# A change to a kernel

A Trainium2 kernel in Tile. Each change is traced through the code before it is run; then its result is given, and at the end why.

## The inputs

From the reference program:

~~~python
D_MODEL = 2048
BATCH = 1
SEQ = 512
DEPTH = 1
D_MIX = D_MODEL
D_A = D_MIX // 2
D_B = D_MIX - D_A
N_HEADS_A = 8
HD_A = D_A // N_HEADS_A
N_GROUPS_B = 8
CHUNK = 128
CONV_W = 3
EMB_DIM = 33
N_BANDS = (EMB_DIM - 1) // 2
FILTER_ORDER = 64
DECAY_TARGET = 1e-2
FAST_DECAY_PCT = 0.3
SLOW_DECAY_PCT = 1.5
D_FF = 5504
D_IN = 2 * D_A + 3 * D_B
EPS = 1e-6
kernel_name = "hybrid_sgu_hyena_convglu_encoder"
_first_inputs = setup_inputs
_narrow_inputs = setup_inputs
~~~

The reference program's inputs, by name, type and shape:

~~~text
x: float32 [1, 512, 2048]
norm1_g: float32 [1, 2048]
w_in: float32 [1, 2048, 5120]
sgu_norm_g: float32 [1, 1024]
sgu_w: float32 [1, 8, 128, 128]
sgu_b: float32 [1, 8, 128]
hy_conv_w: float32 [1, 3, 3072]
hy_conv_b: float32 [1, 3072]
hy_f_w1: float32 [1, 33, 64]
hy_f_b1: float32 [1, 64]
hy_f_w2: float32 [1, 64, 64]
hy_f_b2: float32 [1, 64]
hy_f_w3: float32 [1, 64, 64]
hy_f_b3: float32 [1, 64]
hy_f_freq: float32 [1, 64]
hy_f_wout: float32 [1, 64, 2048]
hy_d_skip: float32 [1, 1024]
outnorm_a_g: float32 [1, 1024]
outnorm_b_g: float32 [1, 1024]
w_out: float32 [1, 2048, 2048]
norm2_g: float32 [1, 2048]
ffn_w_up: float32 [1, 2048, 11008]
ffn_dw_w: float32 [1, 3, 5504]
ffn_dw_b: float32 [1, 5504]
ffn_w_down: float32 [1, 5504, 2048]
final_g: float32 [2048]
~~~

## The kernel

This version passes the check below.

~~~python
import math
from contextlib import ExitStack
from itertools import chain
import numpy as np
import concourse.bass as bass
import concourse.tile as tile
from concourse import mybir
from concourse.masks import make_identity
from concourse._compat import with_exitstack
F32 = mybir.dt.float32
F32R = mybir.dt.float32r
AF = mybir.ActivationFunctionType
ALU = mybir.AluOpType
P = 128
D = 2048
L = 512
NT = L // P
KD = D // P
DA = 1024
CB = 1024
DFF = 5504
NFF = DFF // P
EMB = 33
FO = 64
EPS = 1e-6
NH = 8
CC = 256
NCC = CB // CC
TWO_PI = 2.0 * math.pi
C1 = 6.28125
C2 = float(np.float32(np.float32((TWO_PI - C1) * 2.0**20).round() / 2.0**20))
C3 = float(np.float32(TWO_PI - C1 - C2))
MAGIC = 1.5 * 2.0**23
PI_F = 3.1415925
@with_exitstack
def encoder_kernel(ctx: ExitStack, tc: tile.TileContext, a: dict, out: bass.AP):
    nc = tc.nc
    ACT, DVE, POOL, PE, SP = nc.scalar, nc.vector, nc.gpsimd, nc.tensor, nc.sync
    def f32(ap):
        return ap.bitcast(F32)
    def pool(name, side=None, space=None, stack=None):
        kw = dict(name=name, bufs=1, reuse_waits="tile")
        if side:
            kw["side"] = side
        if space:
            kw["space"] = space
        return (stack or ctx).enter_context(tc.tile_pool(**kw))
    psum = pool("psum", space=bass.MemoryType.PSUM)
    def bank(name):
        return psum.tile([P, 512], F32, tag="mm", name=name, bufs=4)
    def sbank(name):
        return psum.tile([P, 512], F32, tag="sd", name=name, bufs=4)
    const = pool("const")
    wp = pool("wp")
    dram = pool("dram", space=bass.MemoryType.DRAM)
    w_in, w_out = a["w_in"][0], a["w_out"][0]
    w_up, w_dn = a["ffn_w_up"][0], a["ffn_w_down"][0]
    groups = [(j, min(4, NFF - j)) for j in range(0, NFF, 4)]
    last = len(groups) - 1
    plan = []
    def plan_proj(src, c0, nf):
        plan.extend((src, k0, 2, c0, nf * P) for k0 in range(0, KD, 2))
    def plan_down(gi):
        j0, nf = groups[gi]
        for q in range(4):
            plan.extend((w_dn, j0 + k0, min(2, nf - k0), q * 512, 512) for k0 in range(0, nf, 2))
    ffn_order = []
    for gi in range(last):
        ffn_order.append(("gate", gi))
        if gi:
            ffn_order.append(("down", gi - 1))
        ffn_order.append(("value", gi))
    ffn_order += [("gate", last), ("value", last), ("down", last - 1)]
    for c0 in (0, 512, DA, DA + 512):
        plan_proj(w_in, c0, 4)
    for g in range(2):
        plan_proj(w_in, 3 * CB + g * 512, 4)
        plan_proj(w_in, 4 * CB + g * 512, 4)
    for g in range(2):
        plan_proj(w_in, 2 * CB + g * 512, 4)
    on_pool = set()
    for half in range(2):
        for q in range(4):
            plan.extend((w_out, half * 8 + k0, 2, q * 512, 512) for k0 in range(0, 8, 2))
    for kind, gi in ffn_order:
        if kind == "down":
            plan_down(gi)
        else:
            plan_proj(w_up, (0 if kind == "gate" else DFF) + groups[gi][0] * P, groups[gi][1])
    raws, split_units = {}, {}
    st_ = {"dma": 0, "split": 0, "use": 0}
    def load_raw(key):
        src, k0, nk, c0, n = key
        raw = wp.tile([P, 2, 512], F32, tag="raw", name="raw", bufs=3)
        rows = src[k0 * P : (k0 + nk) * P, c0 : c0 + n].rearrange("(k p) c -> p k c", p=P)
        if st_["dma"] == 0:
            for k in range(nk):
                SP.dma_start(raw[:, k : k + 1, :n], rows[:, k : k + 1, :])
        else:
            SP.dma_start(raw[:, :nk, :n], rows)
        return raw
    def exact_pair(hi, lo, src, eng=DVE):
        ACT.copy(hi, src)
        eng.tensor_tensor(lo, src, f32(hi), ALU.subtract)
    def dma_to(n):
        while st_["dma"] < min(n, len(plan)):
            raws[st_["dma"]] = load_raw(plan[st_["dma"]])
            st_["dma"] += 1
    def split_to(n):
        while st_["split"] < min(n, len(plan)):
            i = st_["split"]
            dma_to(i + 1)
            _, _, nk, _, n_ = plan[i]
            raw = raws.pop(i)
            hi = wp.tile([P, 2, 512], F32R, tag="hi", name="hi", bufs=3)
            lo = wp.tile([P, 2, 512], F32R, tag="lo", name="lo", bufs=3)
            if i == 0:
                for k in range(nk):
                    exact_pair(hi[:, k, :n_], lo[:, k, :n_], raw[:, k, :n_])
            else:
                eng = POOL if i in on_pool else DVE
                exact_pair(hi[:, :nk, :n_], lo[:, :nk, :n_], raw[:, :nk, :n_], eng)
            split_units[i] = (hi, lo)
            st_["split"] += 1
    def next_unit(key):
        i = st_["use"]
        assert plan[i][1:] == key[1:] and plan[i][0] is key[0], (i, key)
        split_to(i + 3)
        dma_to(i + 4)
        st_["use"] += 1
        return split_units.pop(i)
    def drain(gen):
        for _ in gen:
            pass
    def mm3(o, ah, al, bh, bl, start, stop):
        PE.matmul(o, ah, bh, start=start, stop=False)
        PE.matmul(o, ah, bl, start=False, stop=False)
        PE.matmul(o, al, bh, start=False, stop=stop)
    right = ExitStack()
    Apool = pool("A", side="right", stack=right)
    hH = Apool.tile([P, KD, L], F32R, name="hH")
    hL = Apool.tile([P, KD, L], F32R, name="hL")
    xs = ExitStack()
    xpool = pool("x", side="right", stack=xs)
    NCOL = a["cols"].shape[1]
    cols1 = const.tile([P, KD + 4], F32, name="cols1")
    ACT.dma_start(cols1, a["cols"][:, : KD + 4])
    fcol = cols1[:, KD:]
    cols = const.tile([P, NCOL], F32, name="cols")
    def col(name, i):
        if name == "norm1":
            return cols1[:, i : i + 1]
        o = COLS[name][0]
        return cols[:, o + i : o + i + 1]
    xq = [xpool.tile([P, 4, L], F32, tag="xq", name="xq", bufs=4) for _ in range(4)]
    def load_x(k, n):
        SP.dma_start(xq[k // 4][:, k % 4 : k % 4 + n, :], a["xT"][:, k : k + n, :])
    load_x(0, 1)
    dma_to(1)
    load_x(1, 1)
    load_x(2, 2)
    dma_to(2)
    load_x(4, 2)
    load_x(6, 2)
    dma_to(3)
    for q in (2, 3):
        load_x(4 * q, 4)
    ident = const.tile([P, P], F32, name="ident")
    make_identity(nc, ident)
    ones = const.tile([P, P], F32, name="ones")
    DVE.memset(ones, 1.0)
    nhalf = const.tile([P, 1], F32, name="nhalf")
    DVE.memset(nhalf, -0.5)
    early = const.tile([P, 1], F32, name="early")
    ACT.activation(early, nhalf, AF.Square)
    left = ExitStack()
    ylp = pool("yl", stack=left)
    def yl(name, dt=F32):
        return ylp.tile([P, L], dt, tag="yl", name=name, bufs=8)
    def rsqrt(r, ss, n):
        DVE.tensor_scalar(r, ss, 1.0 / n, EPS, ALU.mult, ALU.add)
        POOL.tensor_tensor(r, r, nhalf.broadcast_to(list(r.shape)), ALU.pow)
    def rms_col(acc, n, name):
        nt = acc.shape[-1] // P
        o = sbank("mc")
        for t in range(nt):
            PE.matmul(o[:, t : t + 1], acc[:, t * P : (t + 1) * P], ones[:, 0:1], start=True, stop=True)
        r = const.tile([P, NT], F32, tag="rc", name=name, bufs=3)
        rsqrt(r[:, :nt], o[:, :nt], n)
        return r
    def row_of(r, name, nt=NT):
        o = sbank("mr")
        for t in range(nt):
            PE.matmul(o[:, t * P : (t + 1) * P], r[:, t : t + 1].broadcast_to([P, P]), ident, start=True, stop=True)
        row = const.tile([P, L], F32, tag="rb", name=name, bufs=2)
        ACT.copy(row[:, : nt * P], o[:, : nt * P])
        return row
    def square_into(acc, src, tmp, first, eng=None):
        if first:
            ACT.activation(acc, src, AF.Square)
        else:
            ACT.activation(tmp, src, AF.Square)
            (eng or POOL).tensor_tensor(acc, acc, tmp, ALU.add)
    def split_scaled(h, l, src, g):
        ACT.activation(h, src, AF.Copy, scale=g)
        DVE.scalar_tensor_tensor(l, src, g, f32(h), ALU.mult, ALU.subtract)
    acc1 = const.tile([P, L], F32, tag="acc", name="acc1", bufs=1)
    def split_x(k, n):
        for k in range(k, k + n):
            split_scaled(hH[:, k, :], hL[:, k, :], xq[k // 4][:, k % 4, :], col("norm1", k))
    def square_x(k, n):
        for k in range(k, k + n):
            sq = xpool.tile([P, L], F32, tag="sq", name="sq", bufs=4)
            square_into(acc1, xq[k // 4][:, k % 4, :], sq, k == 0)
    khat_d = dram.tile([NCC, P, 4 * 2 * CC], F32, name="khat_d")
    rl1 = const.tile([P, CB // P], F32, name="rl1")
    fs = ExitStack()
    fm = pool("mlp", stack=fs)
    zw = fm.tile([EMB, L + FO], F32, name="zw")
    ACT.dma_start(zw, a["zw"])
    zT, fw1 = zw[:, :L], zw[:, L:]
    fw2 = fm.tile([FO, 3 * FO], F32, name="fw2")
    ACT.dma_start(fw2, a["fw2"])
    hcur = [zT]
    def mlp_mm(i):
        hp = sbank("hp")
        n = FO if i < 2 else P
        w = (fw1, fw2[:, :FO], fw2[:, FO:])[i]
        PE.matmul(hp[:n, :], w, hcur[-1], start=True, stop=True)
        return hp[:n, :]
    def mlp_sin(hp, i):
        n_ = hp.shape[0]
        s = fm.tile([P, L], F32, tag="s", name="s", bufs=1)[:n_, :]
        DVE.tensor_scalar(s, hp, fcol[:n_, i : i + 1], fcol[:n_, 3:4], ALU.add, ALU.mult)
        n = fm.tile([P, L], F32, tag="n", name="n", bufs=1)[:n_, :]
        DVE.tensor_scalar(n, s, 1.0 / TWO_PI, MAGIC, ALU.mult, ALU.add)
        DVE.tensor_scalar(n, n, MAGIC, None, ALU.subtract)
        for c in (C1, C2, C3):
            DVE.scalar_tensor_tensor(s, n, -c, s, ALU.mult, ALU.add)
        DVE.tensor_scalar(s, s, PI_F, -PI_F, ALU.min, ALU.max)
        h = fm.tile([P, L], F32, tag="h", name="h", bufs=1)[:n_, :]
        ACT.activation(h, s, AF.Sin)
        hcur.append(h)
    h3 = fm.tile([P, L], F32R, name="h3")
    h0 = fm.tile([P, P], F32R, name="h0")
    def mlp_out():
        h = hcur[-1]
        t = fm.tile([P, L], F32R, name="h3t")
        ACT.copy(t, h)
        ACT.copy(h3[:FO, :], h[:FO, :])
        DVE.tensor_tensor(h3[FO:, :], h[FO:, :], f32(t[FO:, :]), ALU.subtract)
        DVE.tensor_copy(h0, f32(h3[:, :P]))
        DVE.tensor_scalar(h0[:, 0:1], f32(h0[:, 0:1]), 0.0, None, ALU.mult)
    def load_pair(H, Lo, raw, src, eng=ACT):
        eng.dma_start(raw, src)
        return lambda: exact_pair(H, Lo, raw)
    def forward_mm(cs, tab, rH, rL):
        Hs, Ls = tab
        res = []
        for half in range(2):
            o = sbank("fw")
            ov = o.rearrange("p (m c) -> p m c", m=2)
            for m in range(2):
                r = 2 * half + m
                mm3(ov[:, m, :], Hs[:, r, cs, :], Ls[:, r, cs, :], rH[:, r, :], rL[:, r, :], True, True)
            res.append(o)
        return res
    def butterfly(G, U, T):
        DVE.tensor_tensor(G[:, 0, :, 0, :], U[:, :, 0, :], U[:, :, 1, :], ALU.add)
        DVE.tensor_tensor(G[:, 1, :, 0, :], U[:, :, 0, :], U[:, :, 1, :], ALU.subtract)
        DVE.tensor_tensor(G[:, 0, 0, 1, :], T[:, 0, 0, :], T[:, 1, 1, :], ALU.subtract)
        DVE.tensor_tensor(G[:, 0, 1, 1, :], T[:, 1, 0, :], T[:, 0, 1, :], ALU.add)
        DVE.tensor_tensor(G[:, 1, 0, 1, :], T[:, 0, 0, :], T[:, 1, 1, :], ALU.add)
        DVE.tensor_tensor(G[:, 1, 1, 1, :], T[:, 1, 0, :], T[:, 0, 1, :], ALU.subtract)
    tabH = fm.tile([P, 4, 2, P], F32R, name="tabH")
    tabL = fm.tile([P, 4, 2, P], F32R, name="tabL")
    tab_pair = load_pair(tabH, tabL, fm.tile([P, 4, 2, P], F32, name="traw"), a["fwd"], SP)
    SP.dma_start(cols, a["cols"])
    def filter_pieces(tab):
        fp = fm
        def load(c):
            wr = fp.tile([P, 2, CC], F32, tag="wr", name="wr", bufs=2)
            ACT.dma_start(wr, a["wout"][:, :, c * CC : (c + 1) * CC])
            win = fp.tile([P, NT, CC], F32, tag="win", name="win", bufs=1)
            ACT.dma_start(win, a["win"][:, :, c * CC : (c + 1) * CC])
            return wr, win
        def split_w(wr):
            wH = fp.tile([P, 2, CC], F32R, tag="wH", name="wH", bufs=1)
            wL = fp.tile([FO, 2, CC], F32R, tag="wL", name="wL", bufs=1)
            ACT.copy(wH, wr)
            DVE.tensor_tensor(wL, wr[:FO], f32(wH[:FO]), ALU.subtract)
            return wH, wL
        def norm(c, ab):
            lp = sbank("lp")
            for i in range(2):
                PE.matmul(lp[:, i : i + 1], ab[:, i * P : (i + 1) * P], ones[:, 0:1], start=True, stop=True)
            rr = rl1[:, 2 * c : 2 * c + 2]
            DVE.tensor_scalar(rr, lp[:, 0:2], EPS, None, ALU.add)
            DVE.reciprocal(rr, rr)
            DVE.tensor_scalar(rr, rr, 1.0 / 512.0, None, ALU.mult)
        wr, win = load(0)
        yield
        wH, wL = split_w(wr)
        ab = None
        yield
        fp = pool("filt", stack=fs)
        for c in range(NCC):
            hh = []
            for d in range(2):
                h = fp.tile([P, NT, CC], F32, tag=f"h{d}", name=f"h{d}", bufs=1)
                for half in range(2):
                    o = sbank("fh")
                    ov = o.rearrange("p (m c) -> p m c", m=2)
                    for m in range(2):
                        tt = half * 2 + m
                        lh = h0 if d == 1 and tt == 0 else h3[:, tt * P : (tt + 1) * P]
                        PE.matmul(ov[:, m, :], lh, wH[:, d, :], start=True, stop=False)
                        PE.matmul(ov[:, m, :], lh[:FO], wL[:, d, :], start=False, stop=True)
                    hs = slice(half * 2, half * 2 + 2)
                    DVE.tensor_tensor(h[:, hs, :], ov, win[:, hs, :], ALU.mult)
                hh.append(h)
            if c + 1 < NCC:
                fp, keep_fp = fm, fp
                wr, win = load(c + 1)
                fp = keep_fp
            kout = fp.tile([P, 2, 2, 2, CC], F32, tag="kh", name="kh", bufs=1)
            U = fp.tile([P, 2, 2, CC], F32, tag="U", name="U", bufs=1)
            T = fp.tile([P, 2, 2, CC], F32, tag="T", name="T", bufs=1)
            def part(op):
                s = fp.tile([P, NT, CC], F32, tag="t", name="ksum", bufs=2)
                POOL.tensor_tensor(s, hh[0], hh[1], op)
                sH = fp.tile([P, NT, CC], F32R, tag="kH", name="kH", bufs=1)
                sL = fp.tile([P, NT, CC], F32R, tag="kL", name="kL", bufs=1)
                exact_pair(sH, sL, s)
                return sH, sL
            def combine(cs, b):
                od = fp.tile([P, 512], F32, tag="od", name="od", bufs=1)
                ACT.copy(od, b[1])
                DVE.tensor_tensor(U[:, cs].rearrange("p m c -> p (m c)"), b[0], od, ALU.add)
                DVE.tensor_tensor(T[:, cs, 0, :], b[0][:, :CC], od[:, :CC], ALU.subtract)
            def turned(cs, tab, rH, rL):
                for o, r in zip(xs_, (1, 3)):
                    mm3(o[:, cs * CC : (cs + 1) * CC], tab[0][:, r, cs, :], tab[1][:, r, cs, :],
                        rH[:, r, :], rL[:, r, :], True, True)
            pr = part(ALU.add)
            yield
            if c:
                norm(c - 1, ab)
            yield
            yield
            b0 = forward_mm(0, tab, *pr)
            xs_ = [sbank("fx") for _ in range(2)]
            turned(1, tab, *pr)
            yield
            combine(0, b0)
            pr = part(ALU.subtract)
            if c + 1 < NCC:
                fp, keep_fp = fm, fp
                wH, wL = split_w(wr)
                fp = keep_fp
            yield
            yield
            turned(0, tab, *pr)
            b1 = forward_mm(1, tab, *pr)
            mag = []
            for d in range(2):
                m = fp.tile([P, NT, CC], F32, tag="t", name="mag", bufs=2)
                ACT.activation(m, hh[d], AF.Abs)
                mag.append(m)
            yield
            od = fp.tile([P, 512], F32, tag="od", name="od", bufs=1)
            ACT.copy(od, xs_[1])
            DVE.tensor_tensor(
                T[:, :, 1, :], xs_[0].rearrange("p (s c) -> p s c", s=2), od.rearrange("p (s c) -> p s c", s=2),
                ALU.subtract,
            )
            combine(1, b1)
            POOL.tensor_tensor(mag[0], mag[0], mag[1], ALU.add)
            yield
            butterfly(kout, U, T)
            SP.dma_start(khat_d[c], kout.rearrange("p i s m c -> p (i s m c)"))
            ab = fp.tile([P, CC], F32, tag="ab", name="ab", bufs=1)
            DVE.tensor_reduce(ab, mag[0].rearrange("p t c -> p c t"), mybir.AxisListType.X, ALU.add)
        yield
        norm(NCC - 1, ab)
    def projA(src, c0, nf, done, rhs=None):
        ps = [bank("pa") for _ in range(nf)]
        for k0 in range(0, KD, 2):
            hi, lo = next_unit((src, k0, 2, c0, nf * P))
            for kk in range(2):
                k = k0 + kk
                bh, bl = rhs(k) if rhs else (hH[:, k, :], hL[:, k, :])
                for f in range(nf):
                    fs_ = slice(f * P, (f + 1) * P)
                    mm3(ps[f], hi[:, kk, fs_], lo[:, kk, fs_], bh, bl, k == 0, k == KD - 1)
                if k == KD - 1:
                    done(ps)
                yield
    au = []
    def gate_a(ps):
        es = []
        for o in ps:
            e = yl("au")
            DVE.tensor_tensor(e, o, r1, ALU.mult)
            es.append(e)
        for e in es:
            ACT.activation(e, e, AF.Gelu)
        au.extend(es)
    yps = []
    def ut(name, dt=F32, shape=None):
        return yps[0].tile(shape or [P, L], dt, tag="u", name=name, bufs=8)
    def xt(name, dt=F32, shape=None):
        return yps[0].tile(shape or [P, L], dt, tag="xb", name=name, bufs=8)
    gv = [[None] * 2 for _ in range(NT)]
    ssv = const.tile([P, NT, 2], F32, name="ssv")
    def projB(g):
        ps = [bank("pv") for _ in range(NT)]
        for k0 in range(0, KD, 2):
            hi, lo = next_unit((w_in, k0, 2, DA + g * 512, 512))
            for kk in range(2):
                k = k0 + kk
                for t in range(NT):
                    ts_ = slice(t * P, (t + 1) * P)
                    mm3(ps[t], hH[:, k, ts_], hL[:, k, ts_], hi[:, kk, :], lo[:, kk, :], k == 0, k == KD - 1)
                if k == KD - 1:
                    for t in range(NT):
                        gv[t][g] = ut("gv")
                        ACT.activation(gv[t][g], ps[t], AF.Gelu, scale=r1c[:, t : t + 1])
                    for t in range(NT):
                        sq = mp.tile([P, 512], F32, tag="t0", name="sq", bufs=3)
                        ACT.activation(sq, gv[t][g], AF.Square, accum_out=ssv[:, t, g : g + 1])
                yield
    hy = (lambda i: ("cw", i), lambda i: ("cw", 24 + i), lambda i: ("cw", 48 + i), lambda i: ("cb", i))
    ug, x0 = [], []
    def eo(ap):
        return ap.rearrange("p (r m) -> p m r", r=4)
    def pairs(ap):
        return ap.rearrange("p (m r) -> p m r", r=4)
    def conv3(pl, ps, r, names, fb, to=None):
        w0, w1, w2_, b = (lambda i, n=n: col(*n(fb + i)) for n in names)
        es = []
        for o in ps:
            e = pl.tile([P, L], F32, tag="ev", name="ev", bufs=4)
            if to:
                DVE.tensor_tensor(eo(e), pairs(o), pairs(r), ALU.mult)
            else:
                DVE.tensor_tensor(e, o, r, ALU.mult)
            es.append(e)
        for f, e in enumerate(es):
            d = to(f) if to else pl.tile([P, L], F32, tag="cv", name="cv", bufs=2)
            ACT.activation(d, e, AF.Identity, bias=b(f), scale=w1(f))
            if to:
                moves = ((P, L, 0, w0), (1, P, 3 * P, w0), (0, 3 * P, P, w2_), (3 * P, L - 1, 1, w2_))
            else:
                moves = ((1, L, 0, w0), (0, L - 1, 1, w2_))
            for a_, z_, from_, w in moves:
                dd = d[:, a_:z_]
                DVE.scalar_tensor_tensor(dd, e[:, from_ : from_ + z_ - a_], w(f), dd, ALU.mult, ALU.add)
            yield f, d
    def passing(name):
        return lambda f: mp.tile([P, L], F32, tag="cv", name=name, bufs=2)
    def take_x1(ps):
        n = len(ug)
        for f, cv in conv3(mp, ps, r1, hy, 8 + n, lambda f: ut("u")):
            ug.append(cv)
    def take_v(g):
        def take(ps):
            for f, cv in conv3(mp, ps, r1, hy, 16 + g * 4, passing("v")):
                t = ug[g * 4 + f]
                POOL.tensor_tensor(t, t, cv, ALU.mult)
        return take
    def take_x0(ps):
        for f, cv in conv3(mp, ps, r1, hy, len(x0), lambda f: xt("x0")):
            x0.append(cv)
    main = chain(
        projA(w_in, 0, 4, gate_a), projA(w_in, 512, 4, gate_a), projB(0), projB(1),
        projA(w_in, 3 * CB, 4, take_x1), projA(w_in, 4 * CB, 4, take_v(0)),
        projA(w_in, 3 * CB + 512, 4, take_x1), projA(w_in, 4 * CB + 512, 4, take_v(1)),
        projA(w_in, 2 * CB, 4, take_x0), projA(w_in, 2 * CB + 512, 4, take_x0),
    )
    pos = [0]
    def go_to(n):
        while pos[0] < n:
            next(main)
            pos[0] += 1
    fgen = filter_pieces((tabH, tabL))
    split_x(0, 1)
    split_to(1)
    split_x(1, 1)
    go_to(1)
    hp = mlp_mm(0)
    split_x(2, 2)
    mlp_sin(hp, 0)
    square_x(0, 2)
    go_to(2)
    split_x(4, 2)
    square_x(2, 2)
    go_to(3)
    split_x(6, 2)
    square_x(4, 2)
    go_to(4)
    split_x(8, 2)
    go_to(5)
    hp = mlp_mm(1)
    mlp_sin(hp, 1)
    square_x(6, 2)
    go_to(6)
    split_x(10, 2)
    next(fgen)
    go_to(7)
    split_x(12, 2)
    square_x(8, 2)
    go_to(8)
    hp = mlp_mm(2)
    mlp_sin(hp, 2)
    split_x(14, 2)
    square_x(10, 2)
    tab_pair()
    go_to(9)
    square_x(12, 2)
    next(fgen)
    go_to(10)
    mlp_out()
    square_x(14, 2)
    xs.close()
    n = 12
    go_to(n)
    r1c = rms_col(acc1, D, "r1c")
    while next(fgen, 0) is None:
        n += 1
        go_to(n)
        if n == 14:
            r1 = row_of(r1c, "r1")
    assert n < 47, n
    fs.close()
    yps.append(pool("y", stack=left))
    yp = yps[0]
    ms = ExitStack()
    mp = pool("mix", side="right", stack=ms)
    go_to(47)
    sb = mp.tile([P, NH, P], F32, name="sb")
    ACT.dma_start(
        sb.rearrange("p h i -> p (h i)"), a["sgu_b"][0].rearrange("h i -> (h i)").partition_broadcast(P)
    )
    w2 = mp.tile([P, NH, 2, P], F32R, name="w2")
    go_to(49)
    raw = wp.tile([P, NH, P], F32, tag="raw", name="raw", bufs=3)
    ACT.dma_start(raw, a["sguT"])
    go_to(51)
    exact_pair(w2[:, :, 0, :], w2[:, :, 1, :], raw)
    go_to(64)
    yh = []
    ya_l = []
    def sgu_pieces():
        rv = const.tile([P, NT], F32, name="rv")
        DVE.tensor_tensor(rv, ssv[:, :, 0], ssv[:, :, 1], ALU.add)
        rsqrt(rv, rv, DA)
        acc_a = const.tile([P, L], F32, tag="acc", name="acc_a", bufs=1)
        def zsplit(h):
            zs = gv_of(h)
            zH = xt("zH", F32R, [P, NT, P])
            zL = xt("zL", F32R, [P, NT, P])
            for t in range(NT):
                ACT.activation(zH[:, t, :], zs[t], AF.Copy, scale=rv[:, t : t + 1])
            for t in range(NT):
                DVE.scalar_tensor_tensor(
                    zL[:, t, :], zs[t], rv[:, t : t + 1], f32(zH[:, t, :]), ALU.mult, ALU.subtract
                )
            return zH, zL
        def gv_of(h):
            return [gv[t][h // 4][:, (h % 4) * P : (h % 4 + 1) * P] for t in range(NT)]
        z = [zsplit(0)]
        yield
        for h in range(NH):
            if h + 1 < NH:
                z.append(zsplit(h + 1))
            zH, zL = z[h]
            obs = []
            for half in range(2):
                o = sbank("sg")
                for j in range(2):
                    t = half * 2 + j
                    dst = o[:, j * 256 : (j + 1) * 256]
                    PE.matmul(dst, zH[:, t, :], w2[:, h, :, :], start=True, stop=False)
                    PE.matmul(dst, zL[:, t, :], w2[:, h, :, :], start=False, stop=True)
                obs.append(o.rearrange("p (t w i) -> p t w i", t=2, w=2))
            st = mp.tile([P, NT, P], F32, tag="t0", name="st", bufs=3)
            for half in range(2):
                tl = mp.tile([P, 2, P], F32, tag="tl", name="tl", bufs=2)
                ACT.copy(tl, obs[half][:, :, 1, :])
                DVE.tensor_tensor(st[:, half * 2 : half * 2 + 2, :], obs[half][:, :, 0, :], tl, ALU.add)
            sbb = sb[:, h, :].unsqueeze(1).broadcast_to([P, NT, P])
            DVE.scalar_tensor_tensor(st, st, col("sgu", h), sbb, ALU.mult, ALU.add)
            ya = au[h]
            POOL.tensor_tensor(ya, ya, st.rearrange("p t i -> p (t i)"), ALU.mult)
            sq = mp.tile([P, 512], F32, tag="t0", name="sq", bufs=3)
            square_into(acc_a, ya, sq, h == 0)
            yield
        yield
        yield
        rac = rms_col(acc_a, 1024, "rac")
        yield
        ra = row_of(rac, "ra")
        for h in range(NH):
            ya = mp.tile([P, L], F32, tag="t0", name="yan", bufs=3)
            DVE.tensor_tensor(ya, au[h], ra, ALU.mult)
            H = yp.tile([P, L], F32R, tag="yh", name="yh", bufs=8)
            Lo = yl("ylo", F32R)
            split_scaled(H, Lo, ya, col("oa", h))
            yh.append(H)
            ya_l.append(Lo)
            yield
    sgen = sgu_pieces()
    next(sgen)
    n = 67
    go_to(n)
    while next(sgen, 0) is None:
        n += 2
        go_to(n)
    assert n < 126, n
    go_to(128)
    ms.close()
    ms = ExitStack()
    mp = pool("mix2", side="right", stack=ms)
    ts_k = ExitStack()
    tabp = pool("tabp", stack=ts_k)
    tabH = tabp.tile([P, 4, 2, P], F32R, name="tabH")
    tabL = tabp.tile([P, 4, 2, P], F32R, name="tabL")
    invH = tabp.tile([P, 8, CC], F32R, name="invH")
    invL = tabp.tile([P, 8, CC], F32R, name="invL")
    n = 128
    for H, Lo, src in (
        (tabH, tabL, a["fwd"]),
        (invH[:, :4, :], invL[:, :4, :], a["inv"][:, :4, :]),
        (invH[:, 4:, :], invL[:, 4:, :], a["inv"][:, 4:, :]),
    ):
        split = load_pair(H, Lo, wp.tile(list(H.shape), F32, tag="raw", name="raw", bufs=3), src)
        go_to(n + 3)
        split()
        n += 6
        go_to(n)
    go_to(160)
    ms.close()
    right.close()
    keep = ExitStack()
    kp = pool("keep", side="right", stack=keep)
    xacc = kp.tile([P, KD, L], F32, name="xacc")
    ds_ = ExitStack()
    dp = pool("long", side="right", stack=ds_)
    tab = (tabH, tabL)
    def out_group(half, q, ys, done):
        ps = [(sbank if half and q % 2 else bank)("po") for _ in range(4)]
        for k0 in range(0, 8, 2):
            hi, lo = next_unit((w_out, half * 8 + k0, 2, q * 512, 512))
            for kk in range(2):
                k = k0 + kk
                for f in range(4):
                    fs_ = slice(f * P, (f + 1) * P)
                    mm3(ps[f], hi[:, kk, fs_], lo[:, kk, fs_], *ys(k), k == 0, k == 7)
                if k == 7:
                    done(q, ps)
                yield
    def done_a(q, ps):
        for f, o in enumerate(ps):
            ACT.copy(xacc[:, 4 * q + f, :], o)
    def quad(tag):
        return dp.tile([P, 2, 2, CC], F32, tag=tag, name=tag, bufs=1)
    def flat(ap):
        return ap.rearrange("p m c -> p (m c)")
    def spl(name):
        return dp.tile([P, 4, CC], F32R, tag="spl", name=name, bufs=4)
    yb = {}
    acc_b = const.tile([P, L], F32, tag="acc", name="acc_b", bufs=1)
    conv = {}
    def load_kh(c):
        kh = dp.tile([P, 2, 2, 2 * CC], F32, tag="kh", name="kh", bufs=1)
        SP.dma_start(kh.rearrange("p i s c -> p (i s c)"), khat_d[c])
        conv[c] = {"kh": kh}
    def turn(c):
        H, Lo = spl("uH"), spl("uL")
        for i in range(2):
            o = sbank("ut")
            for tt in range(NT):
                PE.transpose(o[:, tt * P : (tt + 1) * P], ug[2 * c + i][:, tt * P : (tt + 1) * P], ident)
            ov = o.rearrange("p (t c) -> p t c", t=NT)
            cs = slice(i * P, (i + 1) * P)
            exact_pair(H[:, :, cs], Lo[:, :, cs], ov)
        conv[c]["u"] = (H, Lo)
    def forward(c):
        conv[c]["b"] = [forward_mm(cs, tab, *conv[c]["u"]) for cs in range(2)]
    def products(c):
        bs = conv[c].pop("b")
        G = dp.tile([P, 2, 2, 2, CC], F32, tag="G", name="G", bufs=1)
        U, T = quad("U"), quad("T")
        for cs in range(2):
            ACT.copy(flat(G[:, 1, cs]), bs[cs][1])
        for cs in range(2):
            DVE.tensor_tensor(flat(U[:, cs]), bs[cs][0], flat(G[:, 1, cs]), ALU.add)
            DVE.tensor_tensor(flat(T[:, cs]), bs[cs][0], flat(G[:, 1, cs]), ALU.subtract)
        butterfly(G, U, T)
        conv[c]["G"] = (G, U, T)
    def products2(c):
        (G, U, T), kh = conv[c].pop("G"), conv[c]["kh"]
        for i in range(2):
            vr, vi = flat(G[:, i, 0]), flat(G[:, i, 1])
            kr, ki = kh[:, i, 0, :], kh[:, i, 1, :]
            p1, p2 = flat(U[:, i]), flat(T[:, i])
            DVE.tensor_tensor(p1, vr, kr, ALU.mult)
            POOL.tensor_tensor(p2, vi, ki, ALU.mult)
            DVE.tensor_tensor(vr, vr, ki, ALU.mult)
            POOL.tensor_tensor(vi, vi, kr, ALU.mult)
        for i in range(2):
            vr, vi = flat(G[:, i, 0]), flat(G[:, i, 1])
            p1, p2 = flat(U[:, i]), flat(T[:, i])
            DVE.tensor_tensor(p1, p1, p2, ALU.subtract)
            DVE.tensor_tensor(vr, vr, vi, ALU.add)
        conv[c]["Y"] = (G, U, T)
    def spectra(c, par):
        G, U, T = conv[c]["Y"]
        r0, r1_, i0, i1 = flat(U[:, 0]), flat(U[:, 1]), flat(G[:, 0, 0]), flat(G[:, 1, 0])
        S, op = ((T, ALU.add), (U, ALU.subtract))[par]
        H, Lo = spl("sH"), spl("sL")
        DVE.tensor_tensor(flat(S[:, 0]), r0, r1_, op)
        POOL.tensor_tensor(flat(S[:, 1]), i0, i1, op)
        exact_pair(H, Lo, S.rearrange("p s m c -> p (s m) c"))
        conv[c].setdefault("inv", []).append((H, Lo))
    def inverse(c, par):
        if par == 0:
            conv[c]["o"] = [sbank("iv") for _ in range(2)]
        sH, sL = conv[c]["inv"][par]
        for i in range(2):
            cs = slice(i * P, (i + 1) * P)
            o = conv[c]["o"][i].rearrange("p (q e m) -> p e q m", q=2, e=2)
            for n in range(4):
                mm3(
                    o[:, par],
                    sH[:, n, cs], sL[:, n, cs], invH[:, par * 4 + n, :], invL[:, par * 4 + n, :],
                    n == 0, n == 3,
                )
    def finish(c):
        Dt, St = quad("T"), quad("U")
        for i in range(2):
            ct = 2 * c + i
            du = flat(Dt[:, i])
            ACT.activation(du, ug[ct], AF.Copy, scale=col("dskip", ct))
            DVE.scalar_tensor_tensor(du, conv[c]["o"][i], rl1[:, ct : ct + 1], du, ALU.mult, ALU.add)
            POOL.tensor_tensor(du, du, x0[ct], ALU.mult)
            H, Lo = ut("ybH", F32R), xt("ybL", F32R)
            g = col("ob", ct)
            ACT.activation(pairs(H), eo(du), AF.Copy, scale=g)
            DVE.scalar_tensor_tensor(pairs(Lo), eo(du), g, f32(pairs(H)), ALU.mult, ALU.subtract)
            yb[ct] = (H, Lo)
            if ct == 0:
                ACT.activation(pairs(acc_b), eo(du), AF.Square)
            else:
                sq = flat(St[:, i])
                ACT.activation(pairs(sq), eo(du), AF.Square)
                POOL.tensor_tensor(acc_b, acc_b, sq, ALU.add)
        conv.pop(c)
    ya = lambda k: (yh[k], ya_l[k])
    main = chain(*[out_group(0, q, ya, done_a) for q in range(4)])
    pos = [0]
    load_kh(0)
    go_to(1)
    turn(0)
    for c in range(NCC):
        n = 8 * c
        go_to(n + 3)
        if c:
            inverse(c - 1, 1)
            finish(c - 1)
        go_to(n + 4)
        forward(c)
        go_to(n + 5)
        products(c)
        go_to(n + 6)
        products2(c)
        go_to(n + 8)
        spectra(c, 0)
        if c + 1 < NCC:
            load_kh(c + 1)
            go_to(n + 9)
            spectra(c, 1)
            go_to(n + 10)
            inverse(c, 0)
            turn(c + 1)
    rbs, rbc, ss2s = [], [], []
    def h2_tiles(pl, q):
        return pl.tile([P, 4, L], F32R, name=f"h2H{q}"), pl.tile([P, 4, L], F32R, name=f"h2L{q}")
    h2 = []
    def done_b(q, ps):
        ts_ = []
        for f, o in enumerate(ps):
            t = bo.tile([P, L], F32, tag="ev", name="tb", bufs=4)
            DVE.tensor_tensor(t, o, rbs[0], ALU.mult)
            ts_.append(t)
        for f, t in enumerate(ts_):
            x_ = xacc[:, 4 * q + f, :]
            POOL.tensor_tensor(t, t, res[q][:, f, :], ALU.add)
            DVE.tensor_tensor(x_, x_, t, ALU.add)
    res = []
    def load_res():
        q = len(res)
        t = bo.tile([P, 4, L], F32, tag="res", name="res", bufs=1)
        SP.dma_start(t, a["xT"][:, 4 * q : 4 * q + 4, :])
        res.append(t)
    def norm2(q):
        H, Lo = h2[q]
        if q == 0:
            ss2s.append(const.tile([P, L], F32, tag="acc", name="ss2", bufs=1))
        ss2 = ss2s[0]
        for f in range(4):
            k = 4 * q + f
            split_scaled(H[:, f, :], Lo[:, f, :], xacc[:, k, :], col("norm2", k))
            sq = (bo if q < 3 else A3).tile([P, L], F32, tag="ev", name="sq2", bufs=4 if q < 3 else 2)
            square_into(ss2, xacc[:, k, :], sq, k == 0)
    ybk = lambda k: yb[k]
    main = chain(*[out_group(1, q, ybk, done_b) for q in range(4)])
    pos = [0]
    go_to(1)
    spectra(NCC - 1, 1)
    go_to(2)
    inverse(NCC - 1, 0)
    go_to(3)
    inverse(NCC - 1, 1)
    finish(NCC - 1)
    ds_.close()
    ts_k.close()
    bo = pool("bo", stack=left)
    a2s = ExitStack()
    A2 = pool("A2", side="right", stack=a2s)
    h2.append(h2_tiles(A2, 0))
    load_res()
    go_to(5)
    rbc.append(rms_col(acc_b, 1024, "rbc"))
    go_to(7)
    rbs.append(row_of(rbc[0], "rbb"))
    for q in range(1, 4):
        go_to(8 * q + 2)
        load_res()
        norm2(q - 1)
        if q < 3:
            h2.append(h2_tiles(A2, q))
    go_to(32)
    left.close()
    A3 = pool("A3", side="right", stack=a2s)
    h2.append(h2_tiles(A3, 3))
    fst = ExitStack()
    ff = pool("ffn", stack=fst)
    fw = (lambda i: ("fw", i), lambda i: ("fw", NFF + i), lambda i: ("fw", 2 * NFF + i), lambda i: ("fb", i))
    act, gates = {}, {}
    def hk(k):
        H, Lo = h2[k // 4]
        return H[:, k % 4, :], Lo[:, k % 4, :]
    def gate(gi):
        j0, nf = groups[gi]
        def take(ps):
            gg = []
            for f, cv in conv3(ff, ps, r2[0], fw, j0):
                g_ = ff.tile([P, L], F32, tag="gg", name="gg", bufs=5)
                ACT.activation(g_, cv, AF.Gelu)
                POOL.tensor_tensor(g_, g_, r2[0], ALU.mult)
                gg.append(g_)
            gates[gi] = gg
        return projA(w_up, j0 * P, nf, take, hk)
    def value(gi):
        j0, nf = groups[gi]
        def take(ps):
            aH = ff.tile([P, 4, L], F32R, tag="aH", name="aH", bufs=2)
            aL = ff.tile([P, 4, L], F32R, tag="aL", name="aL", bufs=2)
            gg = gates.pop(gi)
            for f, o in enumerate(ps):
                DVE.tensor_tensor(gg[f], gg[f], o, ALU.mult)
            for f in range(nf):
                exact_pair(aH[:, f, :], aL[:, f, :], gg[f])
            act[gi] = (aH, aL)
        return projA(w_up, DFF + j0 * P, nf, take, hk)
    def down(gi):
        j0, nf = groups[gi]
        aH, aL = act.pop(gi)
        for q in range(4):
            ps = [sbank("pd") for _ in range(4)]
            for k0 in range(0, nf, 2):
                nk = min(2, nf - k0)
                hi, lo = next_unit((w_dn, j0 + k0, nk, q * 512, 512))
                for kk in range(nk):
                    k = k0 + kk
                    for f in range(4):
                        fs_ = slice(f * P, (f + 1) * P)
                        mm3(ps[f], hi[:, kk, fs_], lo[:, kk, fs_], aH[:, k, :], aL[:, k, :], k == 0, k == nf - 1)
                if k0 + nk == nf:
                    for f, o in enumerate(ps):
                        x_ = xacc[:, 4 * q + f, :]
                        DVE.tensor_tensor(x_, x_, o, ALU.add)
                yield
    r2 = []
    for kind, gi in ffn_order:
        if kind == "gate":
            g = gate(gi)
            if gi == 0:
                for n, _ in enumerate(g):
                    if n == 1:
                        norm2(3)
                    if n == 9:
                        r2c = rms_col(ss2s[0], D, "r2c")
                    if n == 11:
                        r2.append(row_of(r2c, "r2"))
            else:
                drain(g)
        elif kind == "value":
            drain(value(gi))
        elif gi < last - 1:
            drain(down(gi))
    a2s.close()
    tail = ExitStack()
    lp_ = pool("last", side="right", stack=tail)
    j0, nf = groups[last]
    lH = lp_.tile([P, nf, D], F32R, name="lH")
    lL = lp_.tile([P, nf, D], F32R, name="lL")
    def last_weights():
        for q in range(4):
            for k0 in range(0, nf, 2):
                nk = min(2, nf - k0)
                raw = load_raw((w_dn, j0 + k0, nk, q * 512, 512))
                cs = slice(q * 512, (q + 1) * 512)
                exact_pair(lH[:, k0 : k0 + nk, cs], lL[:, k0 : k0 + nk, cs], raw[:, :nk, :])
                yield
    lw = last_weights()
    for _ in down(last - 1):
        next(lw, None)
    drain(lw)
    aH, aL = act.pop(last)
    ov = out.rearrange("(k p) t -> p k t", p=P)
    HW = L // 2
    def scale(d, hs, row, eng):
        x_ = xacc[:, d, hs]
        if eng is POOL:
            ACT.activation(x_, x_, AF.Copy, scale=col("final", d))
            POOL.tensor_tensor(x_, x_, row[:, :HW], ALU.mult)
        else:
            DVE.scalar_tensor_tensor(x_, x_, col("final", d), row[:, :HW], ALU.mult, ALU.mult)
        if d < 2 or d % 2:
            e = d if d < 2 else d - 1
            SP.dma_start(ov[:, e : d + 1, hs], xacc[:, e : d + 1, hs])
    nt = HW // P
    def rms3():
        ms_ = [sbank("ms") for _ in range(nt)]
        def add(sq, first, final):
            for t in range(nt):
                PE.matmul(
                    ms_[t][:, 0:1], sq[:, t * P : (t + 1) * P], ones[:, 0:1], start=first, stop=final
                )
        def close():
            r = const.tile([P, NT], F32, tag="rc", name="r3c", bufs=3)
            for t in range(nt):
                DVE.tensor_scalar(r[:, t : t + 1], ms_[t][:, 0:1], 1.0 / D, EPS, ALU.mult, ALU.add)
            POOL.tensor_tensor(r[:, :nt], r[:, :nt], nhalf.broadcast_to([P, nt]), ALU.pow)
            return r
        return add, close
    for th in range(2):
        hs = slice(th * HW, (th + 1) * HW)
        accs = [lp_.tile([P, HW], F32, tag=f"ss{i}", name=f"ss{i}", bufs=2) for i in range(2)]
        sqs = []
        for d in range(KD):
            if th and d == KD - 1:
                add, close = rms3()
                add(accs[0], True, False)
                add(accs[1], False, False)
                add(sqs.pop(0), False, False)
            o = (bank if d % 4 else sbank)("pl")
            ds1 = slice(d * P, (d + 1) * P)
            for k in range(nf):
                mm3(o[:, :HW], lH[:, k, ds1], lL[:, k, ds1], aH[:, k, hs], aL[:, k, hs], k == 0, k == nf - 1)
            x_ = xacc[:, d, hs]
            DVE.tensor_tensor(x_, x_, o[:, :HW], ALU.add)
            sq = lp_.tile([P, HW], F32, tag="sq", name="sq3", bufs=6)
            if d < KD - 4 or not th:
                square_into(accs[d % 2], x_, sq, d < 2, (POOL, DVE)[d % 2])
            else:
                ACT.activation(sq, x_, AF.Square)
                sqs.append(sq)
            if th and d == 2:
                add, close = rms3()
                add(accs0[0], True, False)
                add(accs0[1], False, True)
                r3c = close()
            if th and d == 4:
                row = row_of(r3c, "r3", nt)
            if th and 5 <= d < 13:
                scale(2 * d - 10, slice(0, HW), row, DVE)
                scale(2 * d - 9, slice(0, HW), row, POOL)
        accs0 = accs
    for i, sq in enumerate(sqs):
        add(sq, False, i == len(sqs) - 1)
    r3c = close()
    row = row_of(r3c, "r3", HW // P)
    for d in range(KD):
        scale(d, slice(HW, L), row, POOL if d % 3 == 2 else DVE)
    tail.close()
    fst.close()
    keep.close()
def shape_constants():
    perm = np.concatenate([np.arange(r, L, 4) for r in range(4)])
    nb = (EMB - 1) // 2
    t = np.linspace(0.0, 1.0, L, dtype=np.float32)[:, None]
    w = (np.float32(2.0 * math.pi / L) * np.arange(L, dtype=np.float32))[:, None]
    f = np.linspace(1e-4, nb - 1, nb, dtype=np.float32)[None]
    fw = f * w
    z = np.concatenate([t, np.cos(fw), -np.sin(fw)], axis=-1).astype(np.float32)
    zT = np.ascontiguousarray(z[perm].T)
    lo, hi = math.log(1e-2) / 1.5, math.log(1e-2) / 0.3
    deltas = np.abs(np.linspace(lo, hi, CB, dtype=np.float32))
    win = np.exp(-t * deltas[None]).astype(np.float32)[perm]
    win = np.ascontiguousarray(win.reshape(NT, P, CB).transpose(1, 0, 2))
    i = np.arange(P)
    step = 2.0 * math.pi / 2048.0
    m, r, f = np.meshgrid(i, np.arange(4), i, indexing="ij")
    ang = ((2 * f + 1) * (4 * m + r)) % 2048 * step
    fwd = np.stack([np.cos(ang), np.sin(ang)], axis=2).astype(np.float32)
    f, e, kt, q, m = np.meshgrid(i, np.arange(2), np.arange(2), np.arange(2), i, indexing="ij")
    ang = (((2 * (f + 256 * kt) + 1) * (4 * m + 2 * q + e)) % 2048 * step).reshape(P, 2, 2, 256)
    inv = np.stack([np.cos(ang), np.sin(ang)], axis=2).astype(np.float32).reshape(P, 8, 256)
    return {"zT": zT, "win": win, "fwd": np.ascontiguousarray(fwd), "inv": np.ascontiguousarray(inv)}
_VECS = [
    ("norm1", "norm1_g"), ("norm2", "norm2_g"), ("sgu", "sgu_norm_g"), ("oa", "outnorm_a_g"),
    ("ob", "outnorm_b_g"), ("dskip", "hy_d_skip"), ("cb", "hy_conv_b"), ("cw", "hy_conv_w"),
    ("fb", "ffn_dw_b"), ("fw", "ffn_dw_w"), ("final", "final_g"),
]
_SIZES = {
    "norm1": D, "norm2": D, "sgu": DA, "oa": DA, "ob": CB, "dskip": CB, "cb": 3 * CB, "cw": 9 * CB,
    "fb": DFF, "fw": 3 * DFF, "final": D,
}
COLS = {}
_o = 0
for _n, _ in _VECS:
    COLS[_n] = (_o, _SIZES[_n] // P)
    _o += _SIZES[_n] // P + (4 if _n == "norm1" else 0)
_INS = [
    "w_in", "sgu_b", "w_out", "ffn_w_up", "ffn_w_down",
]
def laid_out(inputs, zT):
    g = {n: np.ascontiguousarray(inputs[n]) for n in _INS}
    x = np.asarray(inputs["x"])[0]
    g["xT"] = np.ascontiguousarray(x.T.reshape(KD, P, L).transpose(1, 0, 2))
    cols = [np.asarray(inputs[n]).reshape(-1, P).T for _, n in _VECS]
    mlp = [np.tile(np.asarray(inputs[n])[0], 2)[:, None] for n in ("hy_f_b1", "hy_f_b2", "hy_f_b3", "hy_f_freq")]
    g["cols"] = np.ascontiguousarray(np.concatenate(cols[:1] + mlp + cols[1:], axis=1))
    w = {n: np.asarray(inputs["hy_f_" + n])[0] for n in ("w1", "w2", "w3", "wout")}
    g["zw"] = np.ascontiguousarray(np.concatenate([zT, w["w1"]], axis=1))
    g["fw2"] = np.ascontiguousarray(np.concatenate([w["w2"], w["w3"], w["w3"]], axis=1))
    g["wout"] = np.ascontiguousarray(np.tile(w["wout"].reshape(FO, 2, CB), (2, 1, 1)))
    g["sguT"] = np.ascontiguousarray(np.asarray(inputs["sgu_w"])[0].transpose(2, 0, 1))
    return g
def kernel(**inputs):
    import concourse.bacc as _bacc
    from concourse.bass_utils import run_bass_kernel_spmd as _run
    nc = _bacc.Bacc("TRN2", target_bir_lowering=False, num_devices=1)
    arrays, aps = {}, {}
    tables = shape_constants()
    given = laid_out(inputs, tables.pop("zT"))
    given.update(tables)
    for name, v in given.items():
        arrays[f"in_{name}"] = v
        aps[name] = nc.dram_tensor(f"in_{name}", v.shape, mybir.dt.from_np(v.dtype), kind="ExternalInput").ap()
    out = nc.dram_tensor("out_0", (D, L), F32, kind="ExternalOutput").ap()
    with tile.TileContext(nc) as tc:
        encoder_kernel(tc, aps, out)
    r = _run(nc, [arrays], core_ids=[0])
    return np.ascontiguousarray(r.results[0]["out_0"].T)[None]
~~~

## The check

Each version is built for the chip and then run in the instruction-level simulator with its race detector on. The run must end, and the outputs must be finite and agree with the reference within bounds. A version can fail by a data race, a semaphore race, a deadlock, NaN or inf, wrong values, a read of memory that it has not written, or a refusal by the build. The simulator fills memory that was never written with NaN and refuses most reads of bytes that still belong to an earlier tile. Tile gives a tile its slot at its first write; tiles of one tag take their slots in the order in which the code first writes them, while other ready work may be reordered; a deadlock over slots is found when the kernel is built.

## Change 1, to the kernel above

~~~diff
--- before.py
+++ after.py
@@ -204,14 +204,16 @@
     def split_scaled(h, l, src, g):
         ACT.activation(h, src, AF.Copy, scale=g)
         DVE.scalar_tensor_tensor(l, src, g, f32(h), ALU.mult, ALU.subtract)
-    acc1 = const.tile([P, L], F32, tag="acc", name="acc1", bufs=1)
+    ss1 = const.tile([P, NT], F32, name="ss1")
     def split_x(k, n):
         for k in range(k, k + n):
             split_scaled(hH[:, k, :], hL[:, k, :], xq[k // 4][:, k % 4, :], col("norm1", k))
-    def square_x(k, n):
-        for k in range(k, k + n):
-            sq = xpool.tile([P, L], F32, tag="sq", name="sq", bufs=4)
-            square_into(acc1, xq[k // 4][:, k % 4, :], sq, k == 0)
+    xn = []
+    def load_xn(t):
+        xn.append(xpool.tile([P, D], F32, tag="xn", name="xn", bufs=2))
+        ACT.dma_start(xn[t], a["xN"][:, t, :])
+    def square_x(t):
+        ACT.activation(xn[t], xn[t], AF.Square, accum_out=ss1[:, t : t + 1])
     khat_d = dram.tile([NCC, P, 4 * 2 * CC], F32, name="khat_d")
     rl1 = const.tile([P, CB // P], F32, name="rl1")
     fs = ExitStack()
@@ -286,9 +288,8 @@
             return wr, win
         def split_w(wr):
             wH = fp.tile([P, 2, CC], F32R, tag="wH", name="wH", bufs=1)
-            wL = fp.tile([FO, 2, CC], F32R, tag="wL", name="wL", bufs=1)
-            ACT.copy(wH, wr)
-            DVE.tensor_tensor(wL, wr[:FO], f32(wH[:FO]), ALU.subtract)
+            wL = fp.tile([P, 2, CC], F32R, tag="wL", name="wL", bufs=1)
+            exact_pair(wH, wL, wr)
             return wH, wL
         def norm(c, ab):
             lp = sbank("lp")
@@ -315,7 +316,7 @@
                         tt = half * 2 + m
                         lh = h0 if d == 1 and tt == 0 else h3[:, tt * P : (tt + 1) * P]
                         PE.matmul(ov[:, m, :], lh, wH[:, d, :], start=True, stop=False)
-                        PE.matmul(ov[:, m, :], lh[:FO], wL[:, d, :], start=False, stop=True)
+                        PE.matmul(ov[:, m, :], lh, wL[:, d, :], start=False, stop=True)
                     hs = slice(half * 2, half * 2 + 2)
                     DVE.tensor_tensor(h[:, hs, :], ov, win[:, hs, :], ALU.mult)
                 hh.append(h)
@@ -384,7 +385,7 @@
         yield
         norm(NCC - 1, ab)
     def projA(src, c0, nf, done, rhs=None):
-        ps = [bank("pa") for _ in range(nf)]
+        ps = four("pa", nf) if rhs else [bank("pa") for _ in range(nf)]
         for k0 in range(0, KD, 2):
             hi, lo = next_unit((src, k0, 2, c0, nf * P))
             for kk in range(2):
@@ -491,41 +492,42 @@
     hp = mlp_mm(0)
     split_x(2, 2)
     mlp_sin(hp, 0)
-    square_x(0, 2)
     go_to(2)
     split_x(4, 2)
-    square_x(2, 2)
     go_to(3)
     split_x(6, 2)
-    square_x(4, 2)
     go_to(4)
     split_x(8, 2)
+    load_xn(0)
+    load_xn(1)
     go_to(5)
     hp = mlp_mm(1)
     mlp_sin(hp, 1)
-    square_x(6, 2)
     go_to(6)
     split_x(10, 2)
     next(fgen)
     go_to(7)
     split_x(12, 2)
-    square_x(8, 2)
+    square_x(0)
+    load_xn(2)
     go_to(8)
     hp = mlp_mm(2)
     mlp_sin(hp, 2)
     split_x(14, 2)
-    square_x(10, 2)
+    square_x(1)
+    load_xn(3)
     tab_pair()
     go_to(9)
-    square_x(12, 2)
     next(fgen)
     go_to(10)
     mlp_out()
-    square_x(14, 2)
+    square_x(2)
+    square_x(3)
     xs.close()
     n = 12
     go_to(n)
-    r1c = rms_col(acc1, D, "r1c")
+    r1c = const.tile([P, NT], F32, tag="rc", name="r1c", bufs=3)
+    rsqrt(r1c, ss1, D)
     while next(fgen, 0) is None:
         n += 1
         go_to(n)
@@ -849,6 +851,10 @@
     ff = pool("ffn", stack=fst)
     fw = (lambda i: ("fw", i), lambda i: ("fw", NFF + i), lambda i: ("fw", 2 * NFF + i), lambda i: ("fb", i))
     act, gates = {}, {}
+    turn_ = [0]
+    def four(name, n=4):
+        turn_[0] += 1
+        return [(bank, sbank)[turn_[0] % 2](name) for _ in range(n)]
     def hk(k):
         H, Lo = h2[k // 4]
         return H[:, k % 4, :], Lo[:, k % 4, :]
@@ -879,7 +885,7 @@
         j0, nf = groups[gi]
         aH, aL = act.pop(gi)
         for q in range(4):
-            ps = [sbank("pd") for _ in range(4)]
+            ps = four("pd")
             for k0 in range(0, nf, 2):
                 nk = min(2, nf - k0)
                 hi, lo = next_unit((w_dn, j0 + k0, nk, q * 512, 512))
@@ -1041,6 +1047,7 @@
 def laid_out(inputs, zT):
     g = {n: np.ascontiguousarray(inputs[n]) for n in _INS}
     x = np.asarray(inputs["x"])[0]
+    g["xN"] = np.ascontiguousarray(x.reshape(NT, P, D).transpose(1, 0, 2))
     g["xT"] = np.ascontiguousarray(x.T.reshape(KD, P, L).transpose(1, 0, 2))
     cols = [np.asarray(inputs[n]).reshape(-1, P).T for _, n in _VECS]
     mlp = [np.tile(np.asarray(inputs[n])[0], 2)[:, None] for n in ("hy_f_b1", "hy_f_b2", "hy_f_b3", "hy_f_freq")]
~~~

### Trace

1. The hunks, in order.
- H1: `acc1` (tag "acc") is replaced by `ss1` [128,4]. New tag "xn" in `xpool`, [128,2048] fp32, bufs=2, loaded on the ACT queue and squared in place with `accum_out`. Tag "sq" (bufs=4, [128,512]) leaves `xpool`.
- H2: `wL` grows from [64,2,256] to [128,2,256] and is made by `exact_pair(wH, wL, wr)`.
- H3: the second filter matmul uses all 128 rows of `lh`.
- H4: `projA` with `rhs` takes its banks from `four`.
- H5: the schedule of `load_xn` and `square_x`; `r1c` comes from `rsqrt(r1c, ss1, D)`.
- H6: `four` alternates tags "mm" and "sd", each bufs=4.
- H7: `down` takes its banks from `four`.
- H8: host array `xN`.

2. H1 and H8, layout. `xN[p,t,:]` is token t*128+p. The old `rms_col` put the sum for token t*128+p at `o[p,t]`, since `xT` keeps natural token order. So `ss1[p,t]` matches, and `row_of(r1c)` and the `scale=r1c[:, t:t+1]` in `projB` see the same layout. All four columns are written by `square_x(0..3)` before `rsqrt(r1c, ss1, D)`.

3. "xn" slots. First writes come in the order xn0, xn1, xn2, xn3. xn2 takes xn0's slot after `square_x(0)`, which the code places just before `load_xn(2)`. xn3 follows `square_x(1)` in the same way. The squares need only their own DMA, so no cycle forms. The activation takes an SBUF fp32 operand with a free size of 2048, within the 64K limit, and `ss1[:, t:t+1]` is fp32.

4. Space in the early phase, per partition. `xpool` changes by +16 KiB (2 × 8 KiB) and −8 KiB (4 × 2 KiB), a net +8 KiB.
- Right side: hH+hL 64, xq 32, xn 16 = 112 KiB.
- Left side: `wp` 9 × 4 = 36; `yl` 16; `const` about 9.5 (cols 1.3, ident and ones 1, rb 4, acc 2, small tiles).
- `fm`: zw 2.25, fw2 0.75, s/n/h 6, h3 2, h0 0.5, h3t 2, tables 12, wr 4, win 4, wH/wL 4 = 37.5.
- The total is about 211 KiB before padding, against roughly 208 usable by the Trainium skill page "SBUF — State Buffer".

That is close enough to need a check against another phase of the passing code.

5. The filter phase of the passing code has no `xpool`. It holds 64 + 36 + 16 + 9.5 + 37.5 = 163 KiB plus "filt". "filt" is h0/h1 8, kh 8, U 4, T 4, t 8, kH 4, kL 4, od 2, ab 1 = 43, for a total of 206. So 206 KiB fits.

In bytes, the new early total is 65536 + 32768 + 16384 + 36864 + 16384 = 167936.
- `fm` adds 2304 + 768 + 6144 + 2048 + 512 + 2048 + 12288 + 4096 + 4096 + 4096 = 38400.
- `const` adds cols. Its column count is 20+16+8·4+24+72+43+129+16 = 352, so 1408 B. Then cols1 80, ident and ones 1024, rb 4096, acc 2048, and small tiles of about 300, for about 8950.
- The sum is about 215300 B, against 212992 B for 208 KiB, about 2.3 KiB over.

This sum counts `const` tags ("acc", "rb") and `yl` that are first written later. Whether the builder reserves them from the pool's opening is not in the printed lines. The usable limit is also stated only approximately. A refusal is a real possibility but is not established.

6. H2 and H3. `wout` is tiled twice along partitions, so `wr[64:]` equals `wr[:64]` and all 128 rows of `wL` are written. `h3[:64]` holds the high part and `h3[64:]` the low part. The new matmul adds the lo·lo term, which is a true part of the product. `h0` is [128,128] and fully written. The byte count per partition for `wL` is unchanged, so this hunk is clean.

7. H4, name binding. `four` is defined later than `projA`, but `projA` is a generator and evaluates `four` only with `rhs=hk`. That first happens inside the `ffn_order` loop, after the definition.

8. The alternation, run by hand.
- gate0 has turn 1, so index 1 gives `sbank`: four "sd" tiles.
- value0 has turn 2, so `bank`.
- gate1 has turn 3, "sd".
- down0 q0..3 have turns 4..7: mm, sd, mm, sd.
- value1 has turn 8, "mm".

In the passing code gate0 sat on "mm", which left "sd" free.

9. Does gate0 need another "sd" slot while it holds its four? The four `ps` tiles are first written at k=0 by `mm3(ps[f], ..., k == 0, ...)`, for f=0..3, which fills all four "sd" slots. Inside `enumerate(g)` two more "sd" tiles appear.
- At n == 9, `r2c = rms_col(ss2s[0], D, "r2c")` calls `o = sbank("mc")`, a fifth "sd" tile.
- At n == 11, `row_of` calls `sbank("mr")`, a sixth.

Both are first written after the four `ps` tiles.

10. When do the four `ps` slots free? Their only readers are in `done(ps)` at k=15, that is `conv3(ff, ps, r2[0], fw, j0)`, through `DVE.tensor_tensor(e, o, r, ALU.mult)` with `r = r2[0]`. The chain of needs is then as follows.
- `r2[0]` is the ACT copy of "mr".
- "mr" is the matmul on `r2c`.
- `r2c` is the `rsqrt` of "mc".
- "mc" needs an "sd" slot.
- A slot frees only after a read of `ps[f]`, which needs `r2[0]`.

The cycle is closed. Reordering cannot break it, because tiles of one tag are first written in code order: pa0..pa3 come before "mc". Four slots serve five tiles that must live together.

11. The remaining groups. After gate0, no `sbank` call falls inside a drained group, so each set of four (three for the last group, 43 = 10×4 + 3) waits only on an earlier group's evacuation. `down(last - 1)` interleaves `last_weights`, which uses no PSUM. With `acc1` gone, "acc" starts with `acc_a`, written by Square at h == 0. Nothing further is at fault in these places.

12. Weighing. The "sd" slot cycle of steps 9–10 is certain on every schedule and is found at build time as a deadlock. The space excess of step 5 is about 2 KiB, rests on reservation rules not printed, and could be met first if the pools are laid out before scheduling. It ranks second. The forecast is a deadlock over PSUM "sd" slots in the first FFN gate projection.

Verdict before the run: it deadlocks (chance of passing: 2 in 100).

### Result

The version was refused by the build.

~~~text
ValueError: Not enough space for pool "mlp" with 37.5 kb per partition, max_allocated=0 in MemoryType.SB. There was 35.09375 kb per partition left
  Pool allocated at kernel.py:47
  line 1074, in kernel: encoder_kernel(tc, aps, out)
~~~

## Trying a fix

Step 5 holds: "mlp" wants 37.5 kb, 35.09375 remain, so tag "xn" overdraws by 2.40625. The spent, equal-sized "xq" slots can carry `xn`, keeping the whole-row loads. Steps 8 to 10 name the hidden second fault; `turn_` must start gate0 on "mm".

~~~diff
--- before.py
+++ after.py
@@ -211,5 +211,5 @@
     xn = []
     def load_xn(t):
-        xn.append(xpool.tile([P, D], F32, tag="xn", name="xn", bufs=2))
+        xn.append(xpool.tile([P, D], F32, tag="xq", name="xn", bufs=4))
         ACT.dma_start(xn[t], a["xN"][:, t, :])
     def square_x(t):
@@ -852,5 +852,5 @@
     fw = (lambda i: ("fw", i), lambda i: ("fw", NFF + i), lambda i: ("fw", 2 * NFF + i), lambda i: ("fb", i))
     act, gates = {}, {}
-    turn_ = [0]
+    turn_ = [1]
     def four(name, n=4):
         turn_[0] += 1
~~~

Dropping tag "xn" frees 16 KiB, well beyond the shortfall. Each `load_xn` follows the splits that finish one more `xq` tile, so its slot wait closes no cycle. gate0 now fills "mm", leaving "sd" for "mc" and "mr"; value0 takes "sd" afterwards, and later groups need only earlier evacuations. The remaining risk is a fault in the later filter or tail phases, whose space changes only by the small `ss1`. Chance of passing: 88 in 100.

The patched version passed the check.

The run confirms that the patched version builds and passes the check, though it was not run on a chip. It tests neither hunk alone, so the "sd" cycle and its cure by `turn_` follow from the code only. The patch cures the fault for the check. It gives up the separate buffers: an `xn` load now waits for the splits of an `xq` tile. One "xn" slot, with each load behind the preceding square, would save 8 KiB and also fit by the count, but it was not tried.

## Why change 1 failed

A pool takes its full size while it is open, and all pools open together must fit a partition; the Trainium skill page "SBUF — State Buffer" gives roughly 208 KiB usable. Before the change, the four small "sq" tiles kept pool "x" at 40 KiB, and about 43.1 KiB were left when `fm` opened, enough for it.

On a chip. The build refuses this version, so no program exists and nothing reaches a chip.

The trace in hindsight. Step 5 reached the fault with an excess of "about 2.3 KiB", then set it aside: "A refusal is a real possibility but is not established." Step 12 placed it behind the deadlock: "It ranks second."

Two things went unchecked. The doubt over later-written tags could have been tested against the code: "filt" opens only on the third `next(fgen)`, after `xs.close()`, and "y" only after `fs.close()`, which points to pools holding their full size while open. The message agrees: 64, 48, 36 and 16 KiB for "A", "x", "wp" and "yl", and 35.09375 left of about 208, leave some 8.9 KiB for `const`, which is its size with "rb" and "acc" counted. The order was also left open: the message places the refusal inside `encoder_kernel(tc, aps, out)`, before the `TileContext` exits and slots are scheduled, so it precedes any slot deadlock.

Step 4's `const` "about 9.5" is about 8.75 KiB, so its total becomes 210.25 and the 206 of step 5 becomes 205.25. The "sd" cycle of steps 9 and 10 follows from the code.

To carry over. When a change adds or enlarges a tag in an SBUF pool, add up, at each point while that pool is open, every open pool at full size, later-written tags included, against about 208 KiB per partition. In this build an excess was refused while the kernel function ran, so rank it ahead of a slot deadlock that needs scheduling to appear.
